# First expert pair of the MoE: two up-projection chunks gathered ahead of the rest, and a new choice of the down chunks held outside the weight ring

A Trainium2 kernel in raw Bass, reviewed for correctness before it was run.

## The reference

~~~python
import jax, jax.numpy as jnp
from jax import lax
import numpy as np
D_MODEL = 1024
BATCH = 1
SEQ = 256
DEPTH = 1
CHUNK = 64
N_MEM = 256
EPS = 1e-6
ROPE_THETA = 10000.0
RET_HEADS = 4
RET_DK = 64
RET_DV = 128
SWA_HEADS = 4
SWA_KV_HEADS = 2
SWA_DH = 64
SWA_WINDOW = 128
SWA_WIN_CHUNKS = SWA_WINDOW // CHUNK
MEM_HEADS = 4
MEM_DH = 64
N_EXPERTS = 32
TOP_K = 4
D_EXPERT = D_MODEL
SWIGLU_LIMIT = 7.0
SWIGLU_ALPHA = 1.702
MOE_BLOCK = 256
RET_QK_W = RET_HEADS * RET_DK
RET_V_W = RET_HEADS * RET_DV
SWA_Q_W = SWA_HEADS * SWA_DH
SWA_KV_W = SWA_KV_HEADS * SWA_DH
MEM_Q_W = MEM_HEADS * MEM_DH
MEM_KV_W = 2 * MEM_HEADS * MEM_DH
MIX_WIDTH = RET_V_W + SWA_Q_W + MEM_Q_W
IN_SPLITS = (RET_QK_W, RET_QK_W, RET_V_W, RET_V_W, SWA_Q_W, SWA_KV_W, SWA_KV_W, MEM_Q_W)
IN_WIDTH = RET_QK_W * 2 + RET_V_W * 2 + SWA_Q_W + SWA_KV_W * 2 + MEM_Q_W
kernel_name = "hybrid_retention_swa_memory_moe_block"
def rms_norm(x, g):
    xf = x.astype(jnp.float32)
    y = xf * lax.rsqrt(jnp.mean(xf * xf, axis=-1, keepdims=True) + EPS)
    return (y * g.astype(jnp.float32)).astype(x.dtype)
def rope_tables(positions, dim):
    inv = ROPE_THETA ** (-jnp.arange(0, dim, 2, dtype=jnp.float32) / dim)
    ang = positions.astype(jnp.float32)[..., None] * inv
    return jnp.cos(ang), jnp.sin(ang)
def apply_rope(x, cos, sin):
    x1, x2 = jnp.split(x.astype(jnp.float32), 2, axis=-1)
    c = cos[:, :, None, :]
    s = sin[:, :, None, :]
    return jnp.concatenate([x1 * c - x2 * s, x2 * c + x1 * s], axis=-1).astype(x.dtype)
def retention(q, k, v, g, positions):
    B, S = q.shape[0], q.shape[1]
    nc = S // CHUNK
    f32 = jnp.float32
    cos, sin = rope_tables(positions, RET_DK)
    q = apply_rope(q, cos, sin).astype(f32)
    k = apply_rope(k, cos, sin).astype(f32) * (RET_DK ** -0.5)
    log_gamma = jnp.log1p(-(2.0 ** (-5.0 - jnp.arange(RET_HEADS, dtype=f32))))
    idx = jnp.arange(CHUNK, dtype=f32)
    intra = jnp.exp(log_gamma[:, None, None] * jnp.abs(idx[:, None] - idx[None, :]))
    q_dec = jnp.exp(log_gamma[:, None] * (idx + 1.0)[None, :]).T
    k_dec = jnp.exp(log_gamma[:, None] * (CHUNK - 1.0 - idx)[None, :]).T
    chunk_dec = jnp.exp(log_gamma * CHUNK)
    qc = q.reshape(B, nc, CHUNK, RET_HEADS, RET_DK)
    kc = k.reshape(B, nc, CHUNK, RET_HEADS, RET_DK)
    vc = v.astype(f32).reshape(B, nc, CHUNK, RET_HEADS, RET_DV)
    scores = jnp.einsum('bnihd,bnjhd->bnhij', qc, kc) * intra
    o_intra = jnp.einsum('bnhij,bnjhe->bnihe', scores, vc)
    kv = jnp.einsum('bnjhd,bnjhe->bnhde', kc * k_dec[None, None, :, :, None], vc)
    def step(state, kv_n):
        return state * chunk_dec[None, :, None, None] + kv_n, state
    _, prev = lax.scan(step, jnp.zeros((B, RET_HEADS, RET_DK, RET_DV), f32), jnp.moveaxis(kv, 1, 0))
    prev = jnp.moveaxis(prev, 0, 1)
    o_inter = jnp.einsum('bnihd,bnhde->bnihe', qc * q_dec[None, None, :, :, None], prev)
    o = (o_intra + o_inter).reshape(B, S, RET_HEADS, RET_DV)
    o = o * lax.rsqrt(jnp.mean(o * o, axis=-1, keepdims=True) + EPS)
    o = jax.nn.silu(g.astype(f32)) * o
    return o.reshape(B, S, RET_V_W).astype(v.dtype)
def sliding_window_attention(q, k, v, q_gain, k_gain, sinks, positions):
    B, S = q.shape[0], q.shape[1]
    nc = S // CHUNK
    grp = SWA_HEADS // SWA_KV_HEADS
    f32 = jnp.float32
    cos, sin = rope_tables(positions, SWA_DH)
    q = apply_rope(rms_norm(q, q_gain), cos, sin)
    k = apply_rope(rms_norm(k, k_gain), cos, sin)
    qc = q.astype(f32).reshape(B, nc, CHUNK, SWA_KV_HEADS, grp, SWA_DH)
    kc = k.astype(f32).reshape(B, nc, CHUNK, SWA_KV_HEADS, SWA_DH)
    vc = v.astype(f32).reshape(B, nc, CHUNK, SWA_KV_HEADS, SWA_DH)
    pad = SWA_WIN_CHUNKS - 1
    pw = ((0, 0), (pad, 0), (0, 0), (0, 0), (0, 0))
    kp = jnp.pad(kc, pw)
    vp = jnp.pad(vc, pw)
    kb = jnp.concatenate([kp[:, w:w + nc] for w in range(SWA_WIN_CHUNKS)], axis=2)
    vb = jnp.concatenate([vp[:, w:w + nc] for w in range(SWA_WIN_CHUNKS)], axis=2)
    logits = jnp.einsum('bnihgd,bnjhd->bnhgij', qc, kb) * (SWA_DH ** -0.5)
    key_chunk = (jnp.arange(nc)[:, None] - pad
                 + (jnp.arange(SWA_WIN_CHUNKS * CHUNK) // CHUNK)[None, :])
    valid = key_chunk >= 0
    logits = jnp.where(valid[None, :, None, None, None, :], logits, -jnp.inf)
    sink = sinks.astype(f32).reshape(SWA_KV_HEADS, grp)[None, None, :, :, None, None]
    m = jnp.maximum(jnp.max(logits, axis=-1, keepdims=True), sink)
    p = jnp.exp(logits - m)
    attn = p / (jnp.sum(p, axis=-1, keepdims=True) + jnp.exp(sink - m))
    o = jnp.einsum('bnhgij,bnjhd->bnihgd', attn, vb)
    return o.reshape(B, S, SWA_Q_W).astype(v.dtype)
def memory_attention(q, mk, mv, q_gain, k_gain):
    B, S = q.shape[0], q.shape[1]
    f32 = jnp.float32
    qn = rms_norm(q, q_gain).astype(f32)
    kn = rms_norm(mk, k_gain).astype(f32)
    logits = jnp.einsum('bshd,bmhd->bhsm', qn, kn) * (MEM_DH ** -0.5)
    attn = jax.nn.softmax(logits, axis=-1)
    o = jnp.einsum('bhsm,bmhd->bshd', attn, mv.astype(f32))
    return o.reshape(B, S, MEM_Q_W).astype(mv.dtype)
def moe_ffn(h, w_router, b_router, w_up, b_up, w_down, b_down):
    B, S, D = h.shape
    T = B * S
    TK = T * TOP_K
    ht = h.reshape(T, D)
    logits = (ht @ w_router + b_router).astype(jnp.float32)
    top_val, top_idx = lax.top_k(logits, TOP_K)
    gates = jax.nn.softmax(top_val, axis=-1)
    flat_e = top_idx.reshape(TK).astype(jnp.int32)
    flat_t = jnp.arange(TK, dtype=jnp.int32) // TOP_K
    flat_g = gates.reshape(TK)
    order = jnp.argsort(flat_e)
    se = flat_e[order]
    counts = jnp.zeros((N_EXPERTS,), jnp.int32).at[flat_e].add(1)
    starts = jnp.cumsum(counts) - counts
    padded = ((counts + MOE_BLOCK - 1) // MOE_BLOCK) * MOE_BLOCK
    pad_ends = jnp.cumsum(padded)
    pad_starts = pad_ends - padded
    dest = pad_starts[se] + (jnp.arange(TK, dtype=jnp.int32) - starts[se])
    n_rows = ((TK + MOE_BLOCK - 1) // MOE_BLOCK) * MOE_BLOCK + N_EXPERTS * MOE_BLOCK
    n_blocks = n_rows // MOE_BLOCK
    row_tok = jnp.full((n_rows,), T, jnp.int32).at[dest].set(flat_t[order])
    row_gate = jnp.zeros((n_rows,), jnp.float32).at[dest].set(flat_g[order])
    block_e = jnp.minimum(
        jnp.searchsorted(pad_ends, jnp.arange(n_blocks, dtype=jnp.int32) * MOE_BLOCK, side='right'),
        N_EXPERTS - 1).astype(jnp.int32)
    h_pad = jnp.concatenate([ht, jnp.zeros((1, D), ht.dtype)], axis=0)
    def expert_block(args):
        e, tok, gate = args
        xb = h_pad[tok]
        hu = xb @ w_up[e] + b_up[e]
        x_glu, x_lin = jnp.split(hu, 2, axis=-1)
        x_glu = jnp.minimum(x_glu, SWIGLU_LIMIT)
        x_lin = jnp.clip(x_lin, -SWIGLU_LIMIT, SWIGLU_LIMIT)
        act = x_glu * jax.nn.sigmoid(SWIGLU_ALPHA * x_glu) * (x_lin + 1.0)
        y = act @ w_down[e] + b_down[e]
        return y * gate[:, None].astype(y.dtype)
    y = lax.map(expert_block, (block_e, row_tok.reshape(n_blocks, MOE_BLOCK),
                               row_gate.reshape(n_blocks, MOE_BLOCK)))
    out = jax.ops.segment_sum(y.reshape(n_rows, D), row_tok, num_segments=T + 1)[:T]
    return out.reshape(B, S, D).astype(h.dtype)
def setup_inputs(seed: int = 0) -> dict:
    key = jax.random.key(seed)
    ks = jax.random.split(key, 24)
    f32 = jnp.float32
    nrm = lambda k, shape, s: jax.random.normal(k, shape, f32) * s
    gain = lambda k, shape: 1.0 + 0.02 * jax.random.normal(k, shape, f32)
    x = jax.random.normal(ks[0], (BATCH, SEQ, D_MODEL), f32)
    mem = jax.random.normal(ks[1], (BATCH, N_MEM, D_MODEL), f32)
    offsets = jax.random.randint(ks[2], (BATCH, 1), 0, 64, dtype=jnp.int32) * CHUNK
    positions = (offsets + jnp.arange(SEQ, dtype=jnp.int32)[None, :]).astype(jnp.int32)
    return {
        "x": x,
        "mem": mem,
        "positions": positions,
        "g_mix": gain(ks[3], (DEPTH, D_MODEL)),
        "g_mem": gain(ks[4], (DEPTH, D_MODEL)),
        "w_in": nrm(ks[5], (DEPTH, D_MODEL, IN_WIDTH), D_MODEL ** -0.5),
        "w_mem_kv": nrm(ks[6], (DEPTH, D_MODEL, MEM_KV_W), D_MODEL ** -0.5),
        "swa_q_gain": gain(ks[7], (DEPTH, SWA_DH)),
        "swa_k_gain": gain(ks[8], (DEPTH, SWA_DH)),
        "swa_sinks": nrm(ks[9], (DEPTH, SWA_HEADS), 0.5),
        "mem_q_gain": gain(ks[10], (DEPTH, MEM_DH)),
        "mem_k_gain": gain(ks[11], (DEPTH, MEM_DH)),
        "w_out": nrm(ks[12], (DEPTH, MIX_WIDTH, D_MODEL), MIX_WIDTH ** -0.5),
        "g_ffn": gain(ks[13], (DEPTH, D_MODEL)),
        "w_router": nrm(ks[14], (DEPTH, D_MODEL, N_EXPERTS), D_MODEL ** -0.5),
        "b_router": nrm(ks[15], (DEPTH, N_EXPERTS), 0.01),
        "w_up": nrm(ks[16], (DEPTH, N_EXPERTS, D_MODEL, 2 * D_EXPERT), D_MODEL ** -0.5),
        "b_up": nrm(ks[17], (DEPTH, N_EXPERTS, 2 * D_EXPERT), 0.01),
        "w_down": nrm(ks[18], (DEPTH, N_EXPERTS, D_EXPERT, D_MODEL), D_EXPERT ** -0.5),
        "b_down": nrm(ks[19], (DEPTH, N_EXPERTS, D_MODEL), 0.01),
    }
def reference(x, mem, positions, g_mix, g_mem, w_in, w_mem_kv, swa_q_gain, swa_k_gain, swa_sinks,
              mem_q_gain, mem_k_gain, w_out, g_ffn, w_router, b_router, w_up, b_up, w_down, b_down):
    B, S = x.shape[0], x.shape[1]
    split_at = []
    acc = 0
    for w in IN_SPLITS[:-1]:
        acc += w
        split_at.append(acc)
    for l in range(DEPTH):
        h = rms_norm(x, g_mix[l])
        proj = h @ w_in[l]
        rq, rk, rv, rg, sq, sk, sv, mq = jnp.split(proj, split_at, axis=-1)
        mkv = rms_norm(mem, g_mem[l]) @ w_mem_kv[l]
        mk, mv = jnp.split(mkv, 2, axis=-1)
        n_mem = mem.shape[1]
        o_ret = retention(rq.reshape(B, S, RET_HEADS, RET_DK), rk.reshape(B, S, RET_HEADS, RET_DK),
                          rv.reshape(B, S, RET_HEADS, RET_DV), rg.reshape(B, S, RET_HEADS, RET_DV),
                          positions)
        o_swa = sliding_window_attention(sq.reshape(B, S, SWA_HEADS, SWA_DH),
                                         sk.reshape(B, S, SWA_KV_HEADS, SWA_DH),
                                         sv.reshape(B, S, SWA_KV_HEADS, SWA_DH),
                                         swa_q_gain[l], swa_k_gain[l], swa_sinks[l], positions)
        o_mem = memory_attention(mq.reshape(B, S, MEM_HEADS, MEM_DH),
                                 mk.reshape(B, n_mem, MEM_HEADS, MEM_DH),
                                 mv.reshape(B, n_mem, MEM_HEADS, MEM_DH),
                                 mem_q_gain[l], mem_k_gain[l])
        x = x + jnp.concatenate([o_ret, o_swa, o_mem], axis=-1) @ w_out[l]
        x = x + moe_ffn(rms_norm(x, g_ffn[l]), w_router[l], b_router[l], w_up[l], b_up[l],
                        w_down[l], b_down[l])
    return x
_drawn_inputs = setup_inputs
def setup_inputs(seed=0):
    import zlib
    import numpy as np
    out = dict(_drawn_inputs(seed))
    spreads = {}
    factors = {'g_mem': 7.977,
     'swa_q_gain': 19.191,
     'swa_k_gain': 27.685,
     'swa_sinks': 8.0,
     'mem_q_gain': 6.196,
     'mem_k_gain': 5.577,
     'b_up': 36.727,
     'b_down': 42.49,
     'g_ffn': 4.505,
     'b_router': 7.242}
    for name, (base, spread) in spreads.items():
        noise = np.random.default_rng([zlib.crc32(name.encode()), seed]).standard_normal(out[name].shape)
        drawn = base * np.exp(spread * noise) if base else spread * noise
        out[name] = __import__('jax').numpy.asarray(drawn.astype(out[name].dtype))
    for name, factor in factors.items():
        out[name] = (out[name] * factor).astype(out[name].dtype)
    return out
~~~

## The kernel before

This version passed the check below.

Parts that the change does not touch are left out, as marked.

~~~python
from contextlib import ExitStack
import numpy as np
import concourse.bass as bass
from concourse import mybir
P = 128
CHUNK = 64
EPS = 1e-6
ROPE_THETA = 10000.0
RET_HEADS, RET_DV = 4, 128
SWA_HEADS, SWA_KV_HEADS = 4, 2
MEM_HEADS = 4
DH = 64
TOP_K = 4
LIMIT = 7.0
ALPHA = 1.702
SCALE = DH ** -0.5
MASKED = -1e30
FAR = 1e9
SLOTS = 64
RING = 8
SLOT_COLS = 4096
F32 = mybir.dt.float32
I32 = mybir.dt.int32
U32 = mybir.dt.uint32
ALU = mybir.AluOpType
ACT = mybir.ActivationFunctionType
AX_X = mybir.AxisListType.X
TWO_PI_HI = 6.28125
TWO_PI_MID = float(np.float32(np.round((2 * np.pi - TWO_PI_HI) * 2.0 ** 20) / 2.0 ** 20))
TWO_PI_LO = float(np.float32(2 * np.pi - TWO_PI_HI - TWO_PI_MID))
ROUND = 12582912.0
PI = float(np.float32(np.pi)) - 2.0 ** -22
CONST_WIDTHS = {"ident": P, "inv": DH // 2, "band": 6, "iota": SLOTS, "before": P, "half": 2, "row": 18, "dist": 3 * P}
CONST_FIRST = P + DH // 2
CONST_AT = {}
CONST_COLS = 0
# ... lines 37 to 39 left out
DIST_AT = CONST_AT["dist"][0]
ROW_WIDTHS = {"swa_q": DH, "swa_k": DH, "mem_q": DH, "mem_k": DH, "sinks": SWA_HEADS, "b_router": 32}
ROW_AT = {}
ROW_COLS = 0
# ... lines 44 to 46 left out
def shape_constants(n_experts):
# ... lines 48 to 54 left out
    for key0, frame0, frames in ((0, 0, 2 * P), (P, P, P)):
        m, n = key0 + p[:, None], frame0 + np.arange(frames)[None, :]
        dist.append(np.where(m // CHUNK <= n // CHUNK, np.abs(n - m), FAR))
    put("dist", np.concatenate(dist, 1))
    for frame0, keys in ((0, P), (P, 2 * P)):
        n, m = frame0 + p[:, None], np.arange(0, keys, CHUNK)[None, :]
        ahead = n // CHUNK - m // CHUNK
        band.append(np.where((ahead >= 0) & (ahead <= 1), 0.0, MASKED))
# ... lines 63 to 65 left out
    put("iota", np.broadcast_to(np.arange(SLOTS), (P, SLOTS)))
    put("before", p[:, None] < p[None, :])
    put("half", np.broadcast_to(np.arange(2), (P, 2)))
    pair = np.arange(18) % (n_experts // 2)
    put("row", p[:, None] % n_experts - 2.0 * pair[None, :])
    return c
def layer_kernel(nc, x, mem, positions, norm_gains, w_in, w_mem_kv, small_params, w_out, w_router, w_up, b_up,
                 w_down, b_down, constants, out):
    _, S, D = x.shape
    E = w_router.shape[2]
    F = w_down.shape[2]
    TILES = S // P
    KD = D // P
    KF = F // P
    PAIRS = E // 2
    BLOCKS = S // SLOTS
    N = 512
    MQ_BANKS = RV_BANKS = RET_O_BANKS = (2, 7)
    MEMT_BANKS = MIXED_BANKS = (0, 1, 3, 4)
    HEAD_BANKS = (5, 6, 0, 1)
    RET_BANKS = (3, 2, 7, 4)
    H2_BANKS = (2, 7, 5, 6)
    ROUTE_BANKS = (2, 5)
    LAST_BANKS = (0, 1, 2, 3)
    assert (S, D, F, E) == (256, 1024, 1024, P // 4) and mem.shape[1] == S
    MIX_CHUNKS = 8
    UP_CHUNKS = KD
    DOWN_CHUNKS = KF // 2
    PAIR_CHUNKS = UP_CHUNKS + DOWN_CHUNKS
    assert 2 * PAIR_CHUNKS % RING == 0 and PAIRS % 2 == 0
    LAPS = 2 * PAIR_CHUNKS // RING
    MIX_SLOTS = RING - 2
    OUTSIDE_UP, OUTSIDE_DOWN = 0, UP_CHUNKS
    HALF_OUTSIDE = UP_CHUNKS + 2
    FIRST_UP = 1
    BASE = MIX_CHUNKS - 2
    MIX_LOADS = (2, 2, 1, 1, 1, 1, 0, 0)
    with ExitStack() as ctx:
        def sb(name, shape, dt=F32):
            return ctx.enter_context(nc.sbuf_tensor(name, shape, dt))
        def sem(name):
            return ctx.enter_context(nc.semaphore(name))
        psum = ctx.enter_context(nc.psum_tensor("psum", [P, 8, N], F32))
        ring = sb("ring", [P, MIX_SLOTS, SLOT_COLS])
        xy = sb("xy", [P, TILES, D])
        const = sb("const", [P, DIST_AT])
        ones = sb("ones", [P, P])
        norm_gain = sb("norm_gain", [P, 3 * KD])
        param = sb("param", [P, ROW_COLS])
        wr = sb("wr", [P, KD, E])
        small = sb("small", [P, 224])
        pos_i = sb("pos_i", [P, TILES], I32)
        top_i = sb("top_i", [P, TILES, 8], U32)
        count_i = sb("count_i", [1, 1], I32)
        KIB = 256
        WORK_KIB = 88
        work = sb("work", [P, WORK_KIB * KIB])
        at = [0]
        def carve(cols):
            at[0] += cols
            assert at[0] <= WORK_KIB * KIB
            return work[:, at[0] - cols:at[0]]
        xn = carve(8 * KIB).rearrange("p (t d) -> p t d", t=TILES)
        late_start = at[0]
        hT = carve(8 * KIB).rearrange("p (k n) -> p k n", k=KD)
# ... lines 131 to 153 left out
        turns = start_cols[:, 512:512 + 2 * TILES * (DH // 2)].rearrange("p (a t n) -> p a t n", a=2, t=TILES)
        retP = xn.rearrange("p t d -> p (t d)")[:, 0:1536].rearrange("p (h n) -> p h n", h=RET_HEADS)
        rope_r = xn.rearrange("p t d -> p (t d)")[:, 0:1024].rearrange("p (t n) -> p t n", t=TILES)
        rkT = xn.rearrange("p t d -> p (t d)")[:, 1536:2048].rearrange("p (g n) -> p g n", g=2)
        rqT = mq.rearrange("p t n -> p (t n)").rearrange("p (g n) -> p g n", g=2)
        skT = tmpB[:, 768:1024]
# ... lines 160 to 165 left out
        XT = carve(4 * KIB).rearrange("p (k s) -> p k s", k=KD)
        act_start = at[0]
        actT = carve(4 * KIB).rearrange("p (k s) -> p k s", k=KF)
        sig = carve(4 * KIB)
        sel = carve(1 * KIB).rearrange("p (t s) -> p t s", t=TILES)
        gated = carve(1 * KIB).rearrange("p (t s) -> p t s", t=TILES)
        place = carve(TILES * (BLOCKS * E + 2)).rearrange("p (t c) -> p t c", t=TILES)
        assert at[0] <= cat_end
        at[0] = cat_end
        Y = carve(4 * KIB)
# ... lines 176 to 178 left out
        gates = carve(TILES * E).rearrange("p (t e) -> p t e", t=TILES)
        assert at[0] <= extra_start
        at[0] = extra_start
        slots = [ring[:, s, :] for s in range(MIX_SLOTS)] + [carve(SLOT_COLS), carve(SLOT_COLS)]
        outside_down = carve(SLOT_COLS)
        outside_up = [work[:, start:start + 2 * F] for start in (late_start, act_start)]
# ... lines 185 to 190 left out
        def cols(n):
            used[0] += n
            assert used[0] <= small.shape[1]
            return small[:, used[0] - n:used[0]]
        ss_mem, rs_mem = cols(TILES), cols(TILES)
# ... lines 196 to 213 left out
        def table(shape):
            n = int(np.prod(shape))
            at[0] += n
            assert at[0] <= 2 * F
            names = "abc"[:len(shape)]
            return tables[:, at[0] - n:at[0]].rearrange(f"p ({' '.join(names)}) -> p {' '.join(names)}",
# ... lines 220 to 254 left out
        rqk_done, rqk_ready = sem("rqk_done"), sem("rqk_ready")
        rv_done, rv_ready = sem("rv_done"), sem("rv_ready")
        rg_done, rg_sig, rg_ready = sem("rg_done"), sem("rg_sig"), sem("rg_ready")
        turnedA, turnsA_ready = sem("turnedA"), sem("turnsA_ready")
        turnedB, turnsB_ready = sem("turnedB"), sem("turnsB_ready")
        mem_scored, mem_max_ready, mem_exp, memP_ready = (
            sem("mem_scored"), sem("mem_max_ready"), sem("mem_exp"), sem("memP_ready"))
        swa_scored, swa_max_ready, swa_exp, swaP_ready = (
            sem("swa_scored"), sem("swa_max_ready"), sem("swa_exp"), sem("swaP_ready"))
        ret_scored, retP_ready = sem("ret_scored"), sem("retP_ready")
        memP_turned, memPT_ready = sem("memP_turned"), sem("memPT_ready")
        swaP_turned, swaPT_ready = sem("swaP_turned"), sem("swaPT_ready")
        mem_read, swa_read, ret_read = sem("mem_read"), sem("swa_read"), sem("ret_read")
        cat_mem, cat_swa, ret_gated, ret_turned, cat_ret = (
            sem("cat_mem"), sem("cat_swa"), sem("ret_gated"), sem("ret_turned"), sem("cat_ret"))
        mixed, x2_ready, xn2_ready = sem("mixed"), sem("x2_ready"), sem("xn2_ready")
        h2_turned, h2T_ready, routed, top_ready, top_exp = (
            sem("h2_turned"), sem("h2T_ready"), sem("routed"), sem("top_ready"), sem("top_exp"))
        chosen_ready, gates_ready, placed, count_ready = (
            sem("chosen_ready"), sem("gates_ready"), sem("placed"), sem("count_ready"))
        gates_turned, counted = sem("gates_turned"), sem("counted")
        block_gathered, block_ready = sem("block_gathered"), sem("block_ready")
        sel_ready, gated_ready, whose_ready = sem("sel_ready"), sem("gated_ready"), sem("whose_ready")
        biased, gathered, xt_ready = sem("biased"), sem("gathered"), sem("xt_ready")
        glu_ready, lin1_ready, sig_ready, act_ready = sem("glu_ready"), sem("lin1_ready"), sem("sig_ready"), sem("act_ready")
        up_done = sem("up_done")
        up_read = sem("up_read")
        gated_turned, back_ready = sem("gated_turned"), sem("back_ready")
        act_turned, actT_ready = sem("act_turned"), sem("actT_ready")
        down_half, y_ready, combined, y_added = sem("down_half"), sem("y_ready"), sem("combined"), sem("y_added")
        w_mem_sb = ring[:, 0, :].rearrange("p (k n) -> p k n", k=KD)
        w_mq_sb = ring[:, 2, 0:2048].rearrange("p (k n) -> p k n", k=KD)
        mem_sb = ring[:, 2, 2048:4096].rearrange("p (t d) -> p t d", t=TILES)
        GROUP_SLOTS = (3, 4, 5, 1)
        w_group_sb = [ring[:, s, :].rearrange("p (k n) -> p k n", k=KD) for s in GROUP_SLOTS]
        w_out_sb = [ring[:, n, :].rearrange("p (k n) -> p k n", k=KD) for n in range(2)]
        def in_ring(u, j, first=False):
            g = BASE + u * PAIR_CHUNKS + j + (first and j < UP_CHUNKS)
            return (g + 2) % RING, g // RING - 1
        def chunk_landed(eng, h, u, j, first=False):
            s, lap = in_ring(u, j, first)
            eng.wait_ge(landed[s], h * (16 * LAPS) + 16 * (MIX_LOADS[s] + lap + 1))
            return slots[s]
        def chunks_used(q, j):
            return q * PAIR_CHUNKS + (BASE + j)
        block = ctx.enter_context(nc.Block())
        def overflowing(eng):
            eng.wait_ge(count_ready, 1)
            return eng.value_load(count_i[0:1, 0:1], min_val=0, max_val=S) > SLOTS
        def further_blocks(eng, pair):
            with eng.Fori(1, BLOCKS) as b:
                with eng.Fori(0, PAIRS) as p:
                    pair(b * PAIRS + p, p)
        def further_twos(eng, pair):
            with eng.Fori(1, BLOCKS) as b:
                with eng.Fori(0, PAIRS // 2) as h:
                    for u in range(2):
                        pair(b * (PAIRS // 2) + h, h, u)
        @block.sync
        def _(sp):
# ... lines 315 to 331 left out
            def load(s, p, j):
                if j < UP_CHUNKS:
                    src = w_up[0, bass.ds(2 * p, 2), j * P:(j + 1) * P, :].rearrange("e r n -> r e n")
                    sp.dma_start(slots[s].rearrange("r (e n) -> r e n", e=2), src).then_inc(landed[s], 16)
                    return
                i = j - UP_CHUNKS
                src = w_down[0, bass.ds(2 * p, 2), 2 * i * P:(2 * i + 2) * P, :]
                if i < DOWN_CHUNKS - 1:
                    sp.dma_start(slots[s].rearrange("r (e n) -> r e n", e=2), src.rearrange("e (r k) n -> r e (k n)", k=2)
                                 ).then_inc(landed[s], 16)
                    return
                src = src.rearrange("e (r k) n -> r e k n", k=2)
                dst = slots[s].rearrange("r (e k n) -> r e k n", e=2, k=2)
                for k, done in ((0, last_half_in), (1, landed[s])):
                    sp.dma_start(dst[:, :, k], src[:, :, k]).then_inc(done, 16)
            def pair(h, expert_h, u):
                for j in range(PAIR_CHUNKS):
                    sp.wait_ge(slot_used, h * (2 * PAIR_CHUNKS) + (BASE + u * PAIR_CHUNKS + j - RING + 1))
                    load(in_ring(u, j)[0], expert_h * 2 + u, j)
            def down_half_source(e):
                i = HALF_OUTSIDE - UP_CHUNKS
                return w_down[0, e, 2 * i * P:(2 * i + 2) * P, :].rearrange("(r k) n -> r (k n)", k=2)
            def first_pair():
                ring_chunks = [j for j in range(PAIR_CHUNKS) if j not in (OUTSIDE_UP, OUTSIDE_DOWN)]
                for c, j in enumerate(ring_chunks):
                    s, _ = in_ring(0, j, True)
                    if c < 4:
                        sp.wait_ge(slot_used, c + 3)
                    elif c < 6:
                        sp.wait_ge(ret_turned, TILES)
                    else:
                        sp.wait_ge(slot_used, c + 1)
                    if j == HALF_OUTSIDE:
                        sp.dma_start(slots[s][:, 2 * F:], down_half_source(1)).then_inc(landed[s], 16)
                    else:
                        load(s, 0, j)
                    if c == 5:
                        sp.dma_start(outside_half, down_half_source(0)).then_inc(outside_half_in, 16)
                        i = OUTSIDE_DOWN - UP_CHUNKS
                        sp.dma_start(outside_down.rearrange("r (e n) -> r e n", e=2),
                                     w_down[0, 0:2, 2 * i * P:(2 * i + 2) * P, :].rearrange("e (r k) n -> r e (k n)", k=2)
                                     ).then_inc(outside_down_in, 16)
                    elif c == 7:
                        sp.wait_ge(slot_used, MIX_CHUNKS)
                        sp.wait_ge(routed, TILES)
                        for e in range(2):
                            sp.dma_start(outside_up[e], w_up[0, e, OUTSIDE_UP * P:(OUTSIDE_UP + 1) * P, :]
                                         ).then_inc(outside_up_in, 16)
            def store_result(q_end):
# ... lines 381 to 420 left out
        def _(act):
# ... lines 422 to 434 left out
            for k in range(KD):
                if k % 2 == 0:
                    act.wait_ge(mem_turned, k // 2 + 1)
                nc.scalar.activation(memT[:, k], psum[:, MEMT_BANKS[k // 2], (k % 2) * 256:(k % 2 + 1) * 256], ACT.Copy,
                                     scale=norm_gain[:, KD + k:KD + k + 1]).then_inc(memT_ready, 1)
            act.wait_ge(rstd["x"], 1)
            act.wait_ge(squares["mem"], TILES)
# ... lines 442 to 524 left out
            for t in range(TILES):
# ... lines 526 to 528 left out
                act.wait_ge(rstd["ffn"], t + 1)
                nc.scalar.activation(xn[:, t], xy[:, t], ACT.Copy, scale=rs_ffn[:, t:t + 1]).then_inc(xn2_ready, 1)
                act.wait_ge(top_ready, t + 1)
                nc.scalar.activation(top_g[:, t], top_v[:, t, 0:TOP_K], ACT.Exp, bias=top_neg[:, t:t + 1],
# ... lines 533 to 536 left out
            def pair(q, p):
# ... lines 538 to 548 left out
                for n in range(2):
                    if n == 0:
                        act.wait_ge(down_half, q + 1)
                    else:
                        act.wait_ge(slot_used, chunks_used(q, PAIR_CHUNKS))
                    nc.scalar.activation(Y[:, n * N:(n + 1) * N], psum[:, 4 + n], ACT.Copy).then_inc(y_ready, 1)
            with act.Fori(0, PAIRS) as q:
# ... lines 556 to 559 left out
        def _(dve):
            V = nc.vector
# ... lines 562 to 566 left out
            dve.wait_ge(params_spread, 2)
            V.tensor_copy(norm_gain[:], psum[:, 7, 0:3 * KD]).then_inc(params_ready, 1)
            V.tensor_copy(param[:], psum[:, 7, 64:64 + ROW_COLS]).then_inc(params_ready, 1)
            def turned_gain(dst, src, gain0, k0, kn, n):
                g = norm_gain[:, gain0 + k0:gain0 + k0 + kn].unsqueeze(2).to_broadcast([P, kn, n])
                return V.tensor_tensor(dst, src.rearrange("p (k n) -> p k n", k=kn), g, ALU.mult)
            dve.wait_ge(params_ready, 2)
            for i in range(4):
                dve.wait_ge(x_turned, i + 1)
                turned_gain(hT[:, 2 * i:2 * i + 2], psum[:, 3 + i], 0, 2 * i, 2, 256).then_inc(hT_ready, 1)
            dve.wait_ge(pos_in, 16)
            step(V.tensor_copy(posf, pos_i[:]))
# ... lines 579 to 658 left out
            for h in range(MEM_HEADS):
                dve.wait_ge(mem_scored, h + 1)
                step(V.tensor_reduce(mem_max[:, 2 * h:2 * h + 2], psum[:, HEAD_BANKS[h]].rearrange("p (t n) -> p t n", t=2),
                                     AX_X, ALU.max))
                V.tensor_scalar(mem_neg[:, 2 * h:2 * h + 2], mem_max[:, 2 * h:2 * h + 2], -SCALE, None, ALU.mult
                                ).then_inc(mem_max_ready, 1)
            for h in range(MEM_HEADS):
                dve.wait_ge(mem_exp, 2 * h + 2)
                step(V.reciprocal(mem_inv[:, 2 * h:2 * h + 2], mem_sum[:, 2 * h:2 * h + 2]))
                for t in range(TILES):
                    V.tensor_scalar(memP[:, h, t], memP[:, h, t], mem_inv[:, 2 * h + t:2 * h + t + 1], None, ALU.mult
                                    ).then_inc(memP_ready, 1)
            def by_chunk(a):
# ... lines 672 to 688 left out
            for h in range(SWA_HEADS):
# ... lines 690 to 693 left out
                for t, (lo, hi) in enumerate(((0, P), (P, 3 * P))):
                    V.tensor_scalar(swaP[:, h, lo:hi], swaP[:, h, lo:hi], swa_inv[:, 2 * h + t:2 * h + t + 1], None,
                                    ALU.mult).then_inc(swaP_ready, 1)
            for t in range(TILES):
# ... lines 698 to 712 left out
            def take_h2(c):
                i, t = c // 2, c % 2
                dve.wait_ge(h2_turned, c + 1)
                turned_gain(hT[:, 4 * i:4 * i + 4, t * P:(t + 1) * P], psum[:, H2_BANKS[c]], 2 * KD, 4 * i, 4, P
                            ).then_inc(h2T_ready, 1)
            def choose(t):
# ... lines 719 to 722 left out
                step(V.max(top_v[:, t], logits[:, t]))
                V.tensor_scalar(top_neg[:, t:t + 1], top_v[:, t, 0:1], -1.0, None, ALU.mult).then_inc(top_ready, 1)
                step(V.max_index(top_i[:, t], top_v[:, t], logits[:, t]))
                step(V.tensor_copy(top_x[:, t], top_i[:, t, 0:TOP_K]))
# ... lines 727 to 730 left out
            def weigh(t):
                dve.wait_ge(top_exp, t + 1)
                step(V.reciprocal(top_inv[:, t:t + 1], top_sum[:, t:t + 1]))
                step(V.tensor_scalar(top_g[:, t], top_g[:, t], top_inv[:, t:t + 1], None, ALU.mult))
                step(V.tensor_tensor(hitg[:, t], hits[:, t], top_g[:, t].unsqueeze(2).to_broadcast([P, TOP_K, E]),
                                     ALU.mult))
                V.tensor_reduce(gates[:, t], hitg[:, t].rearrange("p j e -> p e j"), AX_X, ALU.add
                                ).then_inc(gates_ready, 1)
            def build_whose(p):
                V.tensor_scalar(whose.rearrange("p (e s) -> p e s", e=2),
                                constant("half").unsqueeze(2).to_broadcast([P, 2, SLOTS]), constant("row")[:, bass.ds(p, 1)], None,
                                ALU.is_equal).then_inc(whose_ready, 1)
            build_whose(0)
# ... lines 744 to 756 left out
            step(V.scalar_tensor_tensor(out=logits, in0=psum[:, 5, 64:128].rearrange("p (t e) -> p t e", t=TILES),
                                        scalar=1.0, in1=chosen, op0=ALU.add, op1=ALU.mult))
            step(V.tensor_scalar(place[:, :, 0:E], logits, -1.0, None, ALU.add))
            def build_sel(q):
                for t in range(TILES):
                    for e in range(2):
                        last = V.tensor_scalar(sel[:, t, e * SLOTS:(e + 1) * SLOTS], constant("iota"),
                                               place[:, t, bass.ds(2 * q + e, 1)], None, ALU.is_equal)
                last.then_inc(sel_ready, 1)
            def build_gated(q, p):
                for t in range(TILES):
                    for e in range(2):
                        last = V.tensor_scalar(gated[:, t, e * SLOTS:(e + 1) * SLOTS], constant("iota"),
                                               place[:, t, bass.ds(2 * q + e, 1)], gates[:, t, bass.ds(2 * p + e, 1)],
                                               ALU.is_equal, ALU.mult)
                last.then_inc(gated_ready, 1)
            def take_gathered(q, i):
                dve.wait_ge(gathered, 2 * q + (i + 1))
                turned_gain(XT[:, 4 * i:4 * i + 4], psum[:, 6 + i], 2 * KD, 4 * i, 4, P).then_inc(xt_ready, 1)
            def add_combined(q, c, banks=(6, 7, 6, 7)):
                n, t = c // 2, c % 2
                dve.wait_ge(combined, 4 * q + (c + 1))
                part = xy[:, t, n * N:(n + 1) * N]
                V.tensor_tensor(part, psum[:, banks[c]], part, ALU.add).then_inc(y_added, 1)
            build_sel(0)
            for b in range(1, BLOCKS):
                V.tensor_scalar(place[:, :, b * E:(b + 1) * E], logits, -1.0 - b * SLOTS, None, ALU.add)
            dve.wait_ge(counted, 1)
            step(V.tensor_reduce(count_f, psum[:, 4, 256:256 + E], AX_X, ALU.max))
            V.tensor_copy(count_i[:], count_f[0:1]).then_inc(count_ready, 1)
            weigh(1)
            dve.wait_ge(block_gathered, 1)
            V.tensor_scalar(XT[:, FIRST_UP], psum[:, 5, 0:P], norm_gain[:, 2 * KD + FIRST_UP:2 * KD + FIRST_UP + 1], None,
                            ALU.mult).then_inc(block_ready, 1)
            for i in range(2):
                take_gathered(0, i)
            def lin_times_glu(part):
                V.scalar_tensor_tensor(out=lin[:, part], in0=lin[:, part], scalar=1.0, in1=glu[:, part],
                                       op0=ALU.add, op1=ALU.mult).then_inc(lin1_ready, 1)
            def pair(q, p):
                dve.wait_ge(gathered, 2 * q + 2)
                build_sel(q + 1)
                dve.wait_ge(back_ready, q + 1)
                build_gated(q, p)
                dve.wait_ge(biased, q + 1)
                build_whose(p + 1)
                for c in range(4):
                    add_combined(q, c)
                parts = [slice(i * N, (i + 1) * N) for i in range(2)]
                for i, part in enumerate(parts):
                    dve.wait_ge(up_done, 4 * q + (2 * i + 1))
                    V.tensor_scalar(glu[:, part], psum[:, i], LIMIT, None, ALU.min).then_inc(glu_ready, 1)
                    dve.wait_ge(up_done, 4 * q + (2 * i + 2))
                    V.tensor_scalar(lin[:, part], psum[:, 2 + i], LIMIT, -LIMIT, ALU.min, ALU.max).then_inc(up_read, 1)
                    if i == 0:
# ... lines 812 to 833 left out
        def _(pe):
# ... lines 835 to 843 left out
            def turn_rows(src, banks, arrived, done):
                for t in range(TILES):
                    pe.wait_ge(arrived[t], 16)
                    for k in range(KD):
                        c = (k % 2) * 256 + t * P
                        mm = turn(psum[:, banks[k // 2], c:c + P], src[:, t, k * P:(k + 1) * P])
                        if t == TILES - 1 and k % 2 == 1:
                            mm.then_inc(done, 1)
            turn_rows(xy, (3, 4, 5, 6), x_in, x_turned)
            pe.wait_ge(params_ready, 2)
            pe.wait_ge(landed[2], 16)
            for t in range(TILES):
                for k in range(KD):
                    if t == 0 and k % 2 == 0:
                        pe.wait_ge(hT_ready, k // 2 + 1)
                    mm = pe.matmul(psum[:, MQ_BANKS[t], 0:256], hT[:, k, t * P:(t + 1) * P], w_mq_sb[:, k],
# ... lines 860 to 870 left out
            def project(n, t, b, done, steps=range(KD), used=0):
                pe.wait_ge(landed[GROUP_SLOTS[n]], 16)
                for k in steps:
                    mm = pe.matmul(psum[:, b], hT[:, k, t * P:(t + 1) * P], w_group_sb[n][:, k],
                                   start=k == 0, stop=k == KD - 1)
                    if used and k == steps[0]:
                        mm.then_inc(slot_used, used)
                if k == KD - 1:
# ... lines 879 to 969 left out
            for g in range(2):
                pe.wait_ge(swaPT_ready, 2 * g + 2)
                for c, (t, b) in enumerate(((0, 0), (1, 0), (1, 1))):
                    for r in range(2):
                        h = 2 * g + r
                        first = g * 256 + t * P
                        mm = pe.matmul(psum[r * DH:(r + 1) * DH, 4, first:first + P], sv[:, b, g * DH:(g + 1) * DH],
                                       swaPT[:, h, c * P:(c + 1) * P], start=b == 0, stop=b == t)
            mm.then_inc(swa_read, 1)
            def mix(c, steps):
                n, t = c // 2, c % 2
                for i in steps:
                    k = (6, 7, 4, 5, 0, 1, 2, 3)[i]
                    if i == 4 and n == 0:
                        pe.wait_ge(cat_ret, t + 1)
                    mm = pe.matmul(psum[:, MIXED_BANKS[c]], catT[:, k, t * P:(t + 1) * P],
# ... lines 986 to 988 left out
            def turn_h2(c):
                i, t = c // 2, c % 2
                pe.wait_ge(x2_ready, c + 1)
                for k in range(4):
                    first = (4 * i + k) * P
                    mm = turn(psum[:, H2_BANKS[c], k * P:(k + 1) * P], xy[:, t, first:first + P])
                    if k == 0 and c in (1, 3):
                        mm.then_inc(slot_used, 1)
                mm.then_inc(h2_turned, 1)
# ... lines 998 to 1030 left out
            def bias(p, banks):
                for n in banks:
                    rows = slice(n * E, (n + 1) * E)
                    mm = pe.matmul(psum[:, n], whose[rows, :], bup_rows[rows, :], start=True, stop=False,
                                   skip_group_check=True)
                return mm
            def gather(q):
                pe.wait_ge(sel_ready, q + 1)
                for k in range(KD):
                    c = (k % 4) * P
                    for t in range(TILES):
                        mm = pe.matmul(psum[:, 6 + k // 4, c:c + P], xn[:, t, k * P:(k + 1) * P], sel[:, t],
                                       start=t == 0, stop=t == TILES - 1)
                    if k % 4 == 3:
                        mm.then_inc(gathered, 1)
            pe.wait_ge(bup_in, 16 * 4)
            pe.wait_ge(whose_ready, 1)
            bias(0, (0, 1))
            pe.wait_ge(chosen_ready, 2)
            pe.matmul(psum[:, 5, 64:128], constant("before"), chosen.rearrange("p t e -> p (t e)"), start=True, stop=False)
            pe.matmul(psum[:, 5, 96:128], ones[:], chosen[:, 0], start=False, stop=True).then_inc(placed, 1)
            bias(0, (2, 3)).then_inc(biased, 1)
            pe.matmul(psum[:, 4, 256:256 + E], ones[:], chosen[:, 0], start=True, stop=False)
            pe.matmul(psum[:, 4, 256:256 + E], ones[:], chosen[:, 1], start=False, stop=True).then_inc(counted, 1)
            pe.wait_ge(xn2_ready, 2)
            pe.wait_ge(sel_ready, 1)
            for t in range(TILES):
                mm = pe.matmul(psum[:, 5, 0:P], xn[:, t, FIRST_UP * P:(FIRST_UP + 1) * P], sel[:, t],
                               start=t == 0, stop=t == TILES - 1)
            mm.then_inc(block_gathered, 1)
            pe.wait_ge(count_ready, 1)
            for t in range(TILES):
                pe.wait_ge(gates_ready, t + 1)
                mm = turn(psum[0:E, 4, t * P:(t + 1) * P], gates[:, t])
            mm.then_inc(gates_turned, 1)
            pe.wait_ge(bdown_in, 16)
            def combine(q, c, banks=(6, 7, 6, 7)):
                n, t = c // 2, c % 2
                pe.matmul(psum[:, banks[c]], back[:, t], Y[:, n * N:(n + 1) * N], start=True, stop=True
                          ).then_inc(combined, 1)
            def pair(h, expert_h, u, first=False):
                q = h * 2 + u
                p = expert_h * 2 + u
                if not first:
                    pe.wait_ge(whose_ready, q + 1)
                    pe.wait_ge(up_read, 2 * q)
                    bias(p, range(4)).then_inc(biased, 1)
                order = list(range(UP_CHUNKS))
                if first:
                    order.remove(OUTSIDE_UP)
                    order.insert(UP_CHUNKS - 2, OUTSIDE_UP)
                    pe.wait_ge(block_ready, 1)
                    assert order[0] == FIRST_UP
                for i, j in enumerate(order):
                    if i == (1 if first else 0):
                        if first:
                            gather(0)
                        pe.wait_ge(xt_ready, 2 * q + 1)
                    elif j == UP_CHUNKS // 2:
                        pe.wait_ge(xt_ready, 2 * q + 2)
                    if i == 4:
                        pe.wait_ge(xt_ready, 2 * q + 2)
                        pe.wait_ge(y_ready, 2 * q + 2)
                        pe.wait_ge(back_ready, q + 1)
                        combine(q, 0)
                        combine(q, 1)
                    elif i == 5:
                        for c in (2, 3):
                            pe.wait_ge(y_added, 4 * q + (c - 1))
                            combine(q, c)
                    if first and j == OUTSIDE_UP:
                        pe.wait_ge(outside_up_in, 16 * 2)
                        weights = outside_up
                    else:
                        slot = chunk_landed(pe, h, u, j, first)
                        weights = [slot[:, e * 2 * F:(e + 1) * 2 * F] for e in range(2)]
                    last = i == UP_CHUNKS - 1
                    for n in (0, 2, 1, 3):
                        for e in range(2):
                            r = e * SLOTS
                            mm = pe.matmul(psum[r:r + SLOTS, n], XT[:, j, r:r + SLOTS], weights[e][:, n * N:(n + 1) * N],
                                           start=False, stop=last, skip_group_check=True)
                        if last:
                            mm.then_inc(up_done, 1)
                    if not last and not (first and j == OUTSIDE_UP):
                        mm.then_inc(slot_used, 1)
                pe.wait_ge(gated_ready, q + 1)
                turn(psum[:, 4, 0:P], gated[:, 0]).then_inc(slot_used, 1)
                turn(psum[:, 4, P:2 * P], gated[:, 1]).then_inc(gated_turned, 1)
                pe.wait_ge(y_added, 4 * q + 4)
                gather(q + 1)
                for i in range(2):
                    pe.wait_ge(act_ready, 2 * q + (i + 1))
                    for k in range(4):
                        j = 4 * i + k
                        column = 256 * (j // 2) + j % 2
                        mm = turn(psum[:, i, k * P:(k + 1) * P], sig[:, column:column + 255:2])
                    mm.then_inc(act_turned, 1)
                pe.wait_ge(back_ready, q + 2)
                for i in range(DOWN_CHUNKS):
                    if i % 2 == 0:
                        pe.wait_ge(actT_ready, 2 * q + (i // 2 + 1))
                    outside = first and UP_CHUNKS + i == OUTSIDE_DOWN
                    last = i == DOWN_CHUNKS - 1
                    slot = slots[in_ring(u, UP_CHUNKS + i)[0]]
                    if outside:
                        pe.wait_ge(outside_down_in, 16)
                        slot = outside_down
                    elif last:
                        pe.wait_ge(last_half_in, 16 * q + 16)
                    else:
                        chunk_landed(pe, h, u, UP_CHUNKS + i)
                    weights = [slot[:, e * 2 * F:(e + 1) * 2 * F] for e in range(2)]
                    if first and UP_CHUNKS + i == HALF_OUTSIDE:
                        pe.wait_ge(outside_half_in, 16)
                        weights[0] = outside_half
                    for k in range(2):
                        if last and k == 1:
                            chunk_landed(pe, h, u, UP_CHUNKS + i)
                        for n in range(2):
                            for e in range(2):
                                r = e * SLOTS
                                mm = pe.matmul(psum[r:r + SLOTS, 4 + n], actT[:, 2 * i + k, r:r + SLOTS],
                                               weights[e][:, k * D + n * N:k * D + (n + 1) * N],
                                               start=i == 0 and k == 0, stop=last and k == 1)
                            if last and k == 1 and n == 0:
                                mm.then_inc(down_half, 1)
                    if not outside:
                        mm.then_inc(slot_used, 1)
            def last_share(q_end):
                pe.wait_ge(back_ready, q_end + 1)
                for c in range(4):
                    pe.wait_ge(y_ready, 2 * q_end + (c // 2 + 1))
                    combine(q_end, c, LAST_BANKS)
            pair(0, 0, 0, True)
            pair(0, 0, 1)
            with pe.Fori(1, PAIRS // 2) as h:
                for u in range(2):
                    pair(h, h, u)
            with pe.If(overflowing(pe)):
# ... lines 1171 to 1174 left out
def kernel(**inputs):
# ... lines 1176 to 1189 left out
    args = [nc.dram_tensor(f"in_{name}", a.shape, mybir.dt.from_np(a.dtype), kind="ExternalInput").ap()
            for name, a in arrays.items()]
    out = nc.dram_tensor("out_0", arrays["x"].shape, F32, kind="ExternalOutput").ap()
# ... lines 1193 to 1196 left out
~~~

## The change

The first expert pair should start its up projection sooner. Instead of one 128-row block of gathered tokens made ahead of the full gather, the kernel now makes two (chunks 1 and 2) in PSUM bank 5 and scales both with one Vector instruction, so the TensorEngine can run two weight chunks before it issues `gather(0)`. The down chunk kept whole outside the ring moves from the first to the third, and the chunk with half its weights outside moves from the third to the second. The ring numbering for the first pair is shifted to match, and `first` is passed through the down-phase lookups.

~~~diff
--- before.py
+++ after.py
@@ -94,11 +94,11 @@
     PAIR_CHUNKS = UP_CHUNKS + DOWN_CHUNKS
     assert 2 * PAIR_CHUNKS % RING == 0 and PAIRS % 2 == 0
     LAPS = 2 * PAIR_CHUNKS // RING
     MIX_SLOTS = RING - 2
-    OUTSIDE_UP, OUTSIDE_DOWN = 0, UP_CHUNKS
-    HALF_OUTSIDE = UP_CHUNKS + 2
-    FIRST_UP = 1
+    OUTSIDE_UP, OUTSIDE_DOWN = 0, UP_CHUNKS + 2
+    HALF_OUTSIDE = UP_CHUNKS + 1
+    FIRST_UP = slice(1, 3)
     BASE = MIX_CHUNKS - 2
     MIX_LOADS = (2, 2, 1, 1, 1, 1, 0, 0)
     with ExitStack() as ctx:
         def sb(name, shape, dt=F32):
@@ -272,9 +272,9 @@
             sem("h2_turned"), sem("h2T_ready"), sem("routed"), sem("top_ready"), sem("top_exp"))
         chosen_ready, gates_ready, placed, count_ready = (
             sem("chosen_ready"), sem("gates_ready"), sem("placed"), sem("count_ready"))
         gates_turned, counted = sem("gates_turned"), sem("counted")
-        block_gathered, block_ready = sem("block_gathered"), sem("block_ready")
+        blocks_gathered, blocks_ready = sem("blocks_gathered"), sem("blocks_ready")
         sel_ready, gated_ready, whose_ready = sem("sel_ready"), sem("gated_ready"), sem("whose_ready")
         biased, gathered, xt_ready = sem("biased"), sem("gathered"), sem("xt_ready")
         glu_ready, lin1_ready, sig_ready, act_ready = sem("glu_ready"), sem("lin1_ready"), sem("sig_ready"), sem("act_ready")
         up_done = sem("up_done")
@@ -288,9 +288,9 @@
         GROUP_SLOTS = (3, 4, 5, 1)
         w_group_sb = [ring[:, s, :].rearrange("p (k n) -> p k n", k=KD) for s in GROUP_SLOTS]
         w_out_sb = [ring[:, n, :].rearrange("p (k n) -> p k n", k=KD) for n in range(2)]
         def in_ring(u, j, first=False):
-            g = BASE + u * PAIR_CHUNKS + j + (first and j < UP_CHUNKS)
+            g = BASE + u * PAIR_CHUNKS + j + (first and j < OUTSIDE_DOWN)
             return (g + 2) % RING, g // RING - 1
         def chunk_landed(eng, h, u, j, first=False):
             s, lap = in_ring(u, j, first)
             eng.wait_ge(landed[s], h * (16 * LAPS) + 16 * (MIX_LOADS[s] + lap + 1))
@@ -784,11 +784,10 @@
             dve.wait_ge(counted, 1)
             step(V.tensor_reduce(count_f, psum[:, 4, 256:256 + E], AX_X, ALU.max))
             V.tensor_copy(count_i[:], count_f[0:1]).then_inc(count_ready, 1)
             weigh(1)
-            dve.wait_ge(block_gathered, 1)
-            V.tensor_scalar(XT[:, FIRST_UP], psum[:, 5, 0:P], norm_gain[:, 2 * KD + FIRST_UP:2 * KD + FIRST_UP + 1], None,
-                            ALU.mult).then_inc(block_ready, 1)
+            dve.wait_ge(blocks_gathered, 1)
+            turned_gain(XT[:, FIRST_UP], psum[:, 5, 0:2 * P], 2 * KD, FIRST_UP.start, 2, P).then_inc(blocks_ready, 1)
             for i in range(2):
                 take_gathered(0, i)
             def lin_times_glu(part):
                 V.scalar_tensor_tensor(out=lin[:, part], in0=lin[:, part], scalar=1.0, in1=glu[:, part],
@@ -1053,12 +1052,14 @@
             pe.matmul(psum[:, 4, 256:256 + E], ones[:], chosen[:, 0], start=True, stop=False)
             pe.matmul(psum[:, 4, 256:256 + E], ones[:], chosen[:, 1], start=False, stop=True).then_inc(counted, 1)
             pe.wait_ge(xn2_ready, 2)
             pe.wait_ge(sel_ready, 1)
-            for t in range(TILES):
-                mm = pe.matmul(psum[:, 5, 0:P], xn[:, t, FIRST_UP * P:(FIRST_UP + 1) * P], sel[:, t],
-                               start=t == 0, stop=t == TILES - 1)
-            mm.then_inc(block_gathered, 1)
+            for k in range(2):
+                for t in range(TILES):
+                    first = (FIRST_UP.start + k) * P
+                    mm = pe.matmul(psum[:, 5, k * P:(k + 1) * P], xn[:, t, first:first + P], sel[:, t],
+                                   start=t == 0, stop=t == TILES - 1)
+            mm.then_inc(blocks_gathered, 1)
             pe.wait_ge(count_ready, 1)
             for t in range(TILES):
                 pe.wait_ge(gates_ready, t + 1)
                 mm = turn(psum[0:E, 4, t * P:(t + 1) * P], gates[:, t])
@@ -1078,12 +1079,12 @@
                 order = list(range(UP_CHUNKS))
                 if first:
                     order.remove(OUTSIDE_UP)
                     order.insert(UP_CHUNKS - 2, OUTSIDE_UP)
-                    pe.wait_ge(block_ready, 1)
-                    assert order[0] == FIRST_UP
+                    pe.wait_ge(blocks_ready, 1)
+                    assert order[0:2] == [1, 2]
                 for i, j in enumerate(order):
-                    if i == (1 if first else 0):
+                    if i == (2 if first else 0):
                         if first:
                             gather(0)
                         pe.wait_ge(xt_ready, 2 * q + 1)
                     elif j == UP_CHUNKS // 2:
@@ -1131,23 +1132,23 @@
                     if i % 2 == 0:
                         pe.wait_ge(actT_ready, 2 * q + (i // 2 + 1))
                     outside = first and UP_CHUNKS + i == OUTSIDE_DOWN
                     last = i == DOWN_CHUNKS - 1
-                    slot = slots[in_ring(u, UP_CHUNKS + i)[0]]
+                    slot = slots[in_ring(u, UP_CHUNKS + i, first)[0]]
                     if outside:
                         pe.wait_ge(outside_down_in, 16)
                         slot = outside_down
                     elif last:
                         pe.wait_ge(last_half_in, 16 * q + 16)
                     else:
-                        chunk_landed(pe, h, u, UP_CHUNKS + i)
+                        chunk_landed(pe, h, u, UP_CHUNKS + i, first)
                     weights = [slot[:, e * 2 * F:(e + 1) * 2 * F] for e in range(2)]
                     if first and UP_CHUNKS + i == HALF_OUTSIDE:
                         pe.wait_ge(outside_half_in, 16)
                         weights[0] = outside_half
                     for k in range(2):
                         if last and k == 1:
-                            chunk_landed(pe, h, u, UP_CHUNKS + i)
+                            chunk_landed(pe, h, u, UP_CHUNKS + i, first)
                         for n in range(2):
                             for e in range(2):
                                 r = e * SLOTS
                                 mm = pe.matmul(psum[r:r + SLOTS, 4 + n], actT[:, 2 * i + k, r:r + SLOTS],
~~~

## The check

The check is the build for the chip, then a run in the instruction-level simulator with its race detector on. The run must end, and the outputs must be finite and agree with the reference within bounds. The ways it can end:

A. it passes
B. a data race: two accesses to the same memory (SBUF, PSUM or DRAM) that nothing orders, a PSUM bank conflict among them
C. a semaphore race: a wait that different increments can meet, or an increment or clear that is not ordered with a wait and can change what the wait sees
D. deadlock or hang: instructions wait on each other for ever, whether the build finds the cycle, the simulator stops, or the run times out
E. NaN or inf turns up in an output or on the way
F. wrong values: finite, but they differ from the reference by more than the check allows
G. a read of memory that was never written or still holds another tile's data, or an access out of bounds
H. the build refuses the kernel: no space, an operand or instruction that the hardware rules do not allow, or a check of the builder such as low-precision accumulation
I. the chip stops the program with an error

## The review, before the run

**Ring numbering, first pair.** `g = BASE + u * PAIR_CHUNKS + j + (first and j < OUTSIDE_DOWN)` with BASE 6 and OUTSIDE_DOWN 10 gives:
- j=1..7 get g=8..14, slots 2,3,4,5,6,7,0, lap 0.
- j=8 gets g=15, slot 1, lap 0.
- j=9 gets g=16, slot 2, lap 1.
- j=11 gets g=17, slot 3, lap 1.

The ten loads `[1..9, 11]` therefore visit the same slots in the same order as before. SP's index c still matches its waits: c=8 reloads slot 2 at `slot_used` 9, after j=1, and c=9 reloads slot 3 at 10, after j=2.

**`landed` counts.** Slot 1 needs 16*(2+0+1)=48, from two mix loads and c=7. Slot 2 needs 16*(1+1+1)=48, from one mix load, c=0 and c=8. Slot 3 likewise needs 48. All three down lookups now pass `first`. Without it, j=8 would have resolved to g=14, slot 0.

**`slot_used` counts.** The total is 8 after the mix and 14 after the six ring up chunks before the last. The turn of `gated[:, 0]` makes 15, then j=8, 9 and 11 make 16, 17 and 18. The second pair waits for 11+j:
- j=4 waits 15 for slot 0, freed by the turn after j=7.
- j=5 waits 16 for slot 1, freed by j=8.
- j=6 waits 17 for slot 2, freed by j=9.
- j=7 waits 18 for slot 3, freed by j=11.

ACT's `chunks_used(0, PAIR_CHUNKS)` is 18, still the end of the down phase. A hidden wait on an intermediate down count would now mean a different chunk, but none is visible.

**Outside weights.** `down_half_source` now takes i=1 and `outside_down` takes i=2. Neither is the split last chunk. Slot 2's lower half keeps stale j=1 data at j=9, but `weights[0] = outside_half` replaces it after `outside_half_in`. `outside_down` is read later than before. Its carve is the last in `work`, so no visible later tile reuses it.

**PSUM bank 5.** PE now writes columns 0:256.
- Columns 64:128 held the `placed` sums. DVE reads them before `build_sel(0)`, and PE waits `sel_ready` 1.
- The two start/stop groups are consecutive and on disjoint columns. The Trainium skill's PSUM page says `first_mm` clears the bits of the bank, not its data, so block 0 survives the second start. `gather` already packs four groups into a bank this way.
- DVE reads after `blocks_gathered`, which sits on the last matmul.
- Until `blocks_ready`, PE writes only bank 4. The down phase writes bank 5 later.

**XT.** DVE writes `XT[:, 1:3]` and PE waits `blocks_ready` before j=1 and j=2. `take_gathered(0, 0)` overwrites chunks 0..3 only after `gathered` 1. PE increments that in `gather(0)` at i=2, behind the matmuls of j=1 and j=2. Then i=2 (j=3) waits `xt_ready` 1 and i=3 (j=4) waits 2. Order `[1,2,3,4,5,6,0,7]` satisfies the assert.

**Shapes.** `turned_gain` gets dst [128,2,128], a 256-column source and gains 2*KD+1..2. The matmul slices of `xn` are chunks 1 and 2, so layout and gain agree with `take_gathered`.

**Deadlock.** DVE now waits for `gathered` behind two landed chunks instead of one. Slots 2 and 3 are loaded at `slot_used` 3 and 4, reached in the mix. Nothing in that chain needs DVE's later work.

**Numerics.** The same products are summed. Only the timing and placement of chunks change.

**Least trust:** the memory under `XT[:, 2]`, which DVE now writes earlier, because the early carves it overlays are not shown. `blocks_gathered` follows PE's `xn2_ready` 2 and DVE's own routing, so the mixing phase is over on every engine that used it.

Chances: A 93%, B 2.5%, C 0.5%, D 1%, E 0.5%, F 1%, G 0.5%, H 1%, I 0%.

Forecast: A

## The result

The version passed the check.

## An earlier try

An earlier version of this change failed with a data race:

~~~text
RaceCondition: Single-core race (core 0)
READ(ring) without proper synchronization with prior op WRITE(ring) that updates landed0 to 64, but this READ only waited on landed0 >= 48. The prior op is SDMA packets on HWDGE queue of SP (qSPDynamicHW) engines 0,1,2,3,4,5,6,7,8,9,10,11,12,13,14,15 (#35 on engine 0).
Prior Instruction I-106 :  SP DMACopy wait:S[slot_used]>=15 out=[dt.float32@ring_set:[[24576, 128], [2048, 2], [1, 2048]]] in=[dt.float32@in_w_up_set+5242880:[[2048, 128], [2097152, 2], [1, 2048]]] queue=qSPDynamicHW mode=Copy oob_is_err=True cce_op=AluOpType.bypass single_packet=False ant_dge_precooked=True  update:S[landed0]+=16
Current Instruction I-2113 :  PE Matmult wait:S[landed0]>=48 out=[dt.float32@psum_set+2048:[[4096, 64], [1, 512]]] in=[dt.float32@ring_set:[[24576, 128], [1, 512]], dt.float32@work_set+5120:[[22528, 128], [1, 64]]] start_tensor_calc=True stop_tensor_calc=False tile_size=(128, 64) tile_position=(0, 0) 
~~~

From that version to this one:

~~~diff
--- before.py
+++ after.py
@@ -1127,33 +1127,33 @@
                         column = 256 * (j // 2) + j % 2
                         mm = turn(psum[:, i, k * P:(k + 1) * P], sig[:, column:column + 255:2])
                     mm.then_inc(act_turned, 1)
                 pe.wait_ge(back_ready, q + 2)
                 for i in range(DOWN_CHUNKS):
                     if i % 2 == 0:
                         pe.wait_ge(actT_ready, 2 * q + (i // 2 + 1))
                     outside = first and UP_CHUNKS + i == OUTSIDE_DOWN
                     last = i == DOWN_CHUNKS - 1
-                    slot = slots[in_ring(u, UP_CHUNKS + i)[0]]
+                    slot = slots[in_ring(u, UP_CHUNKS + i, first)[0]]
                     if outside:
                         pe.wait_ge(outside_down_in, 16)
                         slot = outside_down
                     elif last:
                         pe.wait_ge(last_half_in, 16 * q + 16)
                     else:
-                        chunk_landed(pe, h, u, UP_CHUNKS + i)
+                        chunk_landed(pe, h, u, UP_CHUNKS + i, first)
                     weights = [slot[:, e * 2 * F:(e + 1) * 2 * F] for e in range(2)]
                     if first and UP_CHUNKS + i == HALF_OUTSIDE:
                         pe.wait_ge(outside_half_in, 16)
                         weights[0] = outside_half
                     for k in range(2):
                         if last and k == 1:
-                            chunk_landed(pe, h, u, UP_CHUNKS + i)
+                            chunk_landed(pe, h, u, UP_CHUNKS + i, first)
                         for n in range(2):
                             for e in range(2):
                                 r = e * SLOTS
                                 mm = pe.matmul(psum[r:r + SLOTS, 4 + n], actT[:, 2 * i + k, r:r + SLOTS],
                                                weights[e][:, k * D + n * N:k * D + (n + 1) * N],
                                                start=i == 0 and k == 0, stop=last and k == 1)
                             if last and k == 1 and n == 0:
                                 mm.then_inc(down_half, 1)
                     if not outside:
~~~

## Why

The renumbering and the early gather are both ordered by lines that the change keeps or carries along. The earlier try shows one slip that breaks it.

**Down lookups of the first pair.** `(first and j < OUTSIDE_DOWN)` now shifts chunks 8 and 9 as well as the up chunks. SP loads through `in_ring(0, j, True)`, so PE must look up with `first` too. Chunk 8 gets g=15, slot 1, and waits `landed[1]` at 48. Chunk 9 gets g=16, slot 2, also 48. Chunk 11 gets g=17 either way.

The earlier try differs only in the three down lookups, which lacked `first`. Chunk 8 then resolved to g=14, which is slot 0, waiting at 48. The tool names a read of `ring` with `wait:S[landed0]>=48` and `start_tensor_calc=True`. Its output at `psum_set+2048` is bank 4, so it is the first down matmul.

The prior write has `wait:S[slot_used]>=15` and source offset 5242880. That is 4194304 for two experts plus 512 rows of 2048, so it is chunk 4 of the second pair. It has g=22, slot 0, and brings `landed0` to 64. Its wait is met by the turn of `gated[:, 0]`, before the down phase, so nothing held it back from a slot that PE was reading by mistake. That even without the race the data would have been up weights is deduced, not run.

**Slot release.** The first pair adds 6 up chunks, 1 turn and 3 down chunks to 8, giving 18, equal to `chunks_used(0, PAIR_CHUNKS)`. The second pair's chunks 4 to 7 wait 15 to 18. Those are the releases after chunks 7, 8, 9 and 11, in the slots 0, 1, 2 and 3 that they held.

**Outside weights.** `outside_down` and `down_half_source` derive their row index from the two constants, so their contents move with the lookups. The half-filled slot 2 is safe because `weights[0] = outside_half` replaces the stale half after `outside_half_in`. Choosing chunk 11 instead would have met the split load of the last chunk; not run.

**Bank 5.** The two gathered blocks are accumulated one after the other in disjoint columns. The Trainium skill's PSUM page says a first matmul clears the bank's status bits and not its data, so block 0 survives the start of block 1. Interleaving them, with `t` outermost, would have made block 0's second tile overwrite its first (not run). DVE reads only after `blocks_gathered`, which sits on the last matmul.

**XT.** PE waits `blocks_ready`, then uses chunks 1 and 2, and only then issues `gather(0)`. DVE's rewrite of chunks 0 to 3 waits `gathered`, so it follows those matmuls. Leaving `i == 1` would have kept the accesses ordered but lost the intended early start. Moving only the `xt_ready` wait to `i == 2` would have let DVE rewrite `XT[:, 2]` while PE still read it for chunk 2 (neither was run).

The failed read puts `actT` at `work_set+5120`. XT therefore occupies columns 4096 to 5119, between the two `outside_up` areas at 2048 and 5120.

**Not settled.** Whether the checked inputs enter the overflow branch is not shown. No timing is shown, so the gain is unknown. What earlier tiles share XT's columns is in omitted lines; there only the pass speaks.

## On a chip

The shown code leaves at most one `landed` load in flight per slot, and every shown wait on `landed` asks for a full multiple of 16, which is what the Trainium skill's DMA page requires for data to have landed. Block 0 surviving block 1's start in bank 5 rests on the PSUM page's trn2 measurements. No chip run is shown.

## The review in hindsight

The review was right, and the deciding step was the ring numbering: it computed g, slot and lap for every ring chunk of the first pair and then checked that "All three down lookups now pass `first`." Its next sentence, "Without it, j=8 would have resolved to g=14, slot 0", is exactly the fault of the earlier try, and the tool's `landed0` wait of 48 agrees with that arithmetic.

Matching the `slot_used` values of the second pair's chunks 4 to 7 to the chunks that released them closed the other side of the same hazard, since the racing load was one of those four.

The place it trusted least, the memory under `XT[:, 2]`, was a fair choice with the early carves omitted. The review ordered it against the mixing phase but did not compare it with the two `outside_up` loads, which also land in `work` around that time. The address in the later tool message separates them.

## What to carry to other kernels

When a change moves the boundary in a ring-index formula, recompute slot and lap for every chunk on both the loading and the reading side. Check that each lookup resolves to the same slot and lap as its load. Then list which release lets each later load overwrite the slot. A reader that resolves to a neighbouring slot can have its own wait satisfied while the next load into that slot is already allowed to run.
